# A change to a kernel

A Trainium2 kernel in Tile for eight cores. Each change is traced through the code before it is run; then its result is given, and at the end why.

## The inputs

From the reference program:

~~~python
D_MODEL = 2048
BATCH = 1
SEQ = 512
DEPTH = 1
CHUNK = 64
Q_BLOCK = 128
HEAD_DIM = 128
N_FOX_HEADS = D_MODEL // (2 * HEAD_DIM)
N_RET_HEADS = D_MODEL // (2 * HEAD_DIM)
D_FOX = N_FOX_HEADS * HEAD_DIM
D_RET = N_RET_HEADS * HEAD_DIM
D_MIX = D_FOX + D_RET
D_IN = 3 * D_FOX + N_FOX_HEADS + 4 * D_RET
N_GROUPS = 4
EXPERTS_PER_GROUP = 8
N_EXPERTS = N_GROUPS * EXPERTS_PER_GROUP
TOP_K = 2
D_EXPERT = D_MODEL // 4
MOE_BLOCK = 128
ROPE_BASE = 10000.0
EPS = 1e-6
FORGET_BIAS_INIT = 3.0
kernel_name = "hybrid_fox_retention_hmoe_adaln"
_drawn_inputs = setup_float32
def setup_float32(seed: int = 0) -> dict:
    key = jax.random.key(0)
    ks = jax.random.split(key, 20)
    L, D = DEPTH, D_MODEL
    nrm = jax.random.normal
    return {
        "x": nrm(ks[0], (BATCH, SEQ, D), jnp.float32),
        "c": nrm(ks[1], (BATCH, D), jnp.float32),
        "w_ada": nrm(ks[2], (L, D, 6 * D), jnp.float32) * D ** -0.5,
        "b_ada": 0.02 * nrm(ks[3], (L, 6 * D), jnp.float32),
        "norm1_w": 1.0 + 0.01 * nrm(ks[4], (L, D), jnp.float32),
        "w_in": nrm(ks[5], (L, D, D_IN), jnp.float32) * D ** -0.5,
        "forget_bias": FORGET_BIAS_INIT + 0.1 * nrm(ks[6], (L, N_FOX_HEADS), jnp.float32),
        "q_norm_w": 1.0 + 0.01 * nrm(ks[7], (L, HEAD_DIM), jnp.float32),
        "k_norm_w": 1.0 + 0.01 * nrm(ks[8], (L, HEAD_DIM), jnp.float32),
        "ret_norm_w": 1.0 + 0.01 * nrm(ks[9], (L, D_RET), jnp.float32),
        "w_out": nrm(ks[10], (L, D_MIX, D), jnp.float32) * D_MIX ** -0.5,
        "norm2_w": 1.0 + 0.01 * nrm(ks[11], (L, D), jnp.float32),
        "w_coarse": nrm(ks[12], (L, D, N_GROUPS), jnp.float32) * D ** -0.5,
        "b_coarse": 0.01 * nrm(ks[13], (L, N_GROUPS), jnp.float32),
        "w_fine": nrm(ks[14], (L, N_GROUPS, D, EXPERTS_PER_GROUP), jnp.float32) * D ** -0.5,
        "b_fine": 0.01 * nrm(ks[15], (L, N_GROUPS, EXPERTS_PER_GROUP), jnp.float32),
        "w1": nrm(ks[16], (L, N_EXPERTS, D, D_EXPERT), jnp.float32) * D ** -0.5,
        "w3": nrm(ks[17], (L, N_EXPERTS, D, D_EXPERT), jnp.float32) * D ** -0.5,
        "w2": nrm(ks[18], (L, N_EXPERTS, D_EXPERT, D), jnp.float32) * D_EXPERT ** -0.5,
    }
def setup_float32(seed=0):
    import zlib
    import numpy as np
    out = dict(_drawn_inputs(seed))
    spreads = {}
    factors = {'norm1_w': 4.779,
     'forget_bias': 2.883,
     'q_norm_w': 5.334,
     'k_norm_w': 4.419,
     'ret_norm_w': 3.284,
     'norm2_w': 2.886,
     'b_coarse': 3.705,
     'b_fine': 6.961}
    for name, (base, spread) in spreads.items():
        noise = np.random.default_rng([zlib.crc32(name.encode()), seed]).standard_normal(out[name].shape)
        drawn = base * np.exp(spread * noise) if base else spread * noise
        out[name] = __import__('jax').numpy.asarray(drawn.astype(out[name].dtype))
    for name, factor in factors.items():
        out[name] = (out[name] * factor).astype(out[name].dtype)
    return out
def setup_inputs():
    return {k: jnp.asarray(v).astype(jnp.bfloat16) for k, v in setup_float32(0).items()}
~~~

## The kernel

This version passes the check below.

~~~python
import numpy as np
import ml_dtypes
from contextlib import ExitStack
import concourse.bass as bass
import concourse.tile as tile
from concourse import mybir
from concourse.kernels.custom_comms.mesh import tile_mesh_allgather_device, tile_mesh_alltoall_device
F32 = mybir.dt.float32
BF = mybir.dt.bfloat16
F16 = mybir.dt.float16
AF = mybir.ActivationFunctionType
OP = mybir.AluOpType
AX = mybir.AxisListType
EPS = 1e-6
NEG = -1.0e30
GROUPS = [list(range(8))]
def input_shard_spec():
    return {}
def _consts():
    p = np.arange(128)
    c = {}
    k = np.arange(512)
    c["identb"] = np.eye(128, dtype=ml_dtypes.bfloat16)
    sel = np.zeros((12, 512), np.float32)
    for i in range(12):
        sel[i, (i % 4) * 128:(i % 4 + 1) * 128] = 1.0
    c["pack"] = np.concatenate([
        np.where(p[None, :] > p[:, None], NEG, 0.0),
        (p[:, None] < p[None, :]).astype(np.float32),
        np.broadcast_to(np.arange(1, 257, dtype=np.float32)[None, :], (128, 256)),
        -(p[:, None] <= p[None, :]).astype(np.float32)], 1).astype(ml_dtypes.bfloat16)
    c["selk"] = sel.astype(ml_dtypes.bfloat16)
    pos = np.arange(512, dtype=np.float32)
    theta = (np.float32(10000.0) ** (-np.arange(64, dtype=np.float32) / np.float32(64))).astype(np.float32)
    ang = (pos[:, None] * theta[None, :]).astype(np.float32)
    cs = np.stack([np.cos(ang), np.sin(ang)], 1).astype(np.float32)
    c["cs"] = cs.reshape(4, 128, 2, 64).transpose(1, 0, 2, 3).copy()
    lg = np.log(1.0 - 2.0 ** (-5.0 - np.arange(8)))
    d = k[None, :] - p[:, None]
    dt = np.where(d >= 0, np.exp(lg[:, None, None] * np.maximum(d, 0)) * 128.0 ** -0.5, 0.0)
    c["dt"] = dt.astype(np.float32)
    return c
def kernel(tc, ins, outs):
    nc = tc.nc
    out = outs[0]
    V, S, G, T, SY = nc.vector, nc.scalar, nc.gpsimd, nc.tensor, nc.sync
    PE = mybir.EngineType.PE
    pid = nc.partition_id()
    ds = bass.ds
    C = _consts()
    dc = {n: nc.inline_tensor(a, name="k_" + n) for n, a in C.items()}
    K = 1024
    es = ExitStack()
    with es:
        both = {mybir.EngineType.DVE, mybir.EngineType.Activation}
        keep = es.enter_context(tc.tile_pool(name="keep", bufs=1))
        big = es.enter_context(tc.tile_pool(name="big", bufs=1))
        tmp = es.enter_context(tc.tile_pool(name="tmp", bufs=2))
        ps = es.enter_context(tc.tile_pool(name="ps", bufs=8, space=bass.MemoryType.PSUM))
        es.enter_context(tc.manual_schedule(engines={PE, mybir.EngineType.SP}))
        def PS(shape, dt=F32):
            return ps.tile(shape, dt, name="psb", tag="b")
        def A(name, shape, dt, off):
            return big.tile(shape, dt, name=name, bufs=1, offset=int(off * K))
        def KP(name, shape, dt=F32):
            return keep.tile(shape, dt, name=name)
        def T2(name, shape, dt=F32):
            return tmp.tile(shape, dt, name=name, tag="t2", bufs=4)
        def T1(name, shape, dt=F16):
            return tmp.tile(shape, dt, name=name, tag="t1", bufs=6)
        epsc = KP("epsc", [128, 1])
        V.memset(epsc[:], EPS)
        def rsqrt(o, i, n):
            S.activation(o, i, AF.Ln, scale=1.0 / n, bias=epsc[:])
            S.activation(o, o, AF.Exp, scale=-0.5)
        stream = []
        def load(o, i, depth=3):
            d = SY.dma_start(o, i)
            if depth is None:
                return
            if len(stream) >= depth:
                tc.add_manual_dep(d.ins, stream[-depth].ins.name,
                                  mybir.DependencyInfo(mybir.DependencyClass.Sync, mybir.DependencyReason.DATA),
                                  reason="bounded number of loads in flight")
            stream.append(d)
        S.preload_act_table_set("natural_log_exp_and_others")
        vt = KP("vt", [128, 128], BF)
        ct = KP("ct", [128, 16], BF)
        ident = KP("ident", [128, 128], BF)
        fb = KP("fb", [128, 1], BF)
        qkr = KP("qkr", [128, 3, 128], BF)
        ba = ins["b_ada"][0].rearrange("(j c) -> j c", j=6)[:, ds(pid * 256, 256)]
        SY.dma_start(ident[:], dc["identb"][:, :])
        S.dma_start(ct[:], ins["c"][0].rearrange("(p k) -> p k", p=128))
        S.dma_start(vt[0:16, :], ins["norm1_w"][0].rearrange("(k p) -> k p", p=128))
        S.dma_start(vt[32:44, :], ba.rearrange("j (h p) -> j h p", p=128))
        S.dma_start(vt[16:32, :], ins["norm2_w"][0].rearrange("(k p) -> k p", p=128))
        wa_src = ins["w_ada"][0].rearrange("(p k) c -> p k c", k=16)
        wa = {}
        def load_ada(j, off, depth=3):
            wa[j] = A("wa%d" % j, [128, 16, 256], BF, off)
            for q in range(2):
                load(wa[j][:, q * 8:q * 8 + 8, :], wa_src[:, q * 8:q * 8 + 8, ds(pid * 256 + j * 2048, 256)], depth)
        xn = A("xn", [128, 4, 2048], BF, 0)
        x_src = ins["x"][0].rearrange("(t p) d -> p t d", p=128)
        load_ada(1, 96, 3)
        load_ada(0, 104, 3)
        for t in range(4):
            load(xn[:, t, :], x_src[:, t, :])
        win = [A("win%d" % i, [128, 16, 128], BF, 64 + 4 * i) for i in range(7)]
        wf = KP("wf", [128, 16, 8], BF)
        pack = KP("pack", [128, 640], BF)
        selk = KP("selk", [12, 512], BF)
        maskn, tri, iota, ntri = pack[:, 0:128], pack[:, 128:256], pack[:, 256:512], pack[:, 512:640]
        cst = A("cst", [128, 4, 2, 64], F32, 136)
        dtab = A("dtab", [128, 512], F32, 140)
        win_src = ins["w_in"][0].rearrange("(k p) c -> p k c", p=128)
        segs = dict(qa=0, ka=1024, va=2048, qb=3080, kb=4104, vb=5128, gb=6152)
        order = ["qa", "ka", "va", "qb", "kb", "gb", "vb"]
        for i, sname in enumerate(order):
            load(win[i][:], win_src[:, :, ds(pid * 128 + segs[sname], 128)])
            if i == 1:
                load(wf[:], win_src[:, :, 3072:3080], None)
                load(pack[:], dc["pack"][:, :], None)
                load(selk[:], dc["selk"][:, :], None)
                load(fb[:], ins["forget_bias"][0][ds(pid, 1)].partition_broadcast(128), None)
                load(qkr[:, 2, :], ins["ret_norm_w"][0][ds(pid * 128, 128)].partition_broadcast(128), None)
            if i == 0:
                load(qkr[:, 0, :], ins["q_norm_w"][0].partition_broadcast(128), None)
                load(qkr[:, 1, :], ins["k_norm_w"][0].partition_broadcast(128), None)
            if i == 3:
                load(cst[:], dc["cs"][:, :, :, :], None)
            if i == 4:
                load(dtab[:], dc["dt"][:, :, :][ds(pid, 1)].rearrange("o p q -> (o p) q"), None)
        wrb = KP("wrb", [128, 2, 36], BF)
        brow = KP("brow", [128, 36], BF)
        load_ada(4, 48)
        load(wrb[:, :, 0:4], ins["w_coarse"][0][ds(pid * 256, 256), :].rearrange("(h p) e -> p h e", p=128), None)
        load_ada(3, 56)
        for h in range(2):
            load(wrb[:, h, 4:36].rearrange("p (g e) -> p g e", g=4),
                 ins["w_fine"][0][:, ds(pid * 256 + h * 128, 128), :].rearrange("g p e -> p g e"), None)
        load(brow[:, 0:4], ins["b_coarse"][0].partition_broadcast(128), None)
        load(brow[:, 4:36], ins["b_fine"][0].rearrange("g e -> (g e)").partition_broadcast(128), None)
        load_ada(2, 112)
        load_ada(5, 120)
        wout = A("wout", [128, 16, 256], BF, 128)
        wo_src = ins["w_out"][0].rearrange("(k p) c -> p k c", p=128)
        for q in range(2):
            load(wout[:, q * 8:q * 8 + 8, :], wo_src[:, q * 8:q * 8 + 8, ds(pid * 256, 256)])
        wz = KP("wz", [128, 512], BF)
        V.memset(wz[:], 0.0)
        ones = KP("ones", [128, 128], BF)
        V.memset(ones[:], 1.0)
        nonef = KP("nonef", [128, 128])
        V.memset(nonef[:], -1.0)
        onef = KP("onef", [128, 1])
        V.memset(onef[:], 1.0)
        wts = []
        SLOT = [96, 16, 0, 64, 48, 80, 32]
        for e in range(4):
            for nm in ("w1", "w3", "w2"):
                i = len(wts)
                rows = 16 if nm != "w2" else 4
                cols = 512 if nm != "w2" else 2048
                wts.append(A("x%d" % i, [128, rows, cols], BF, SLOT[i % 7]))
        def load_w(i):
            e, nm = i // 3, ("w1", "w3", "w2")[i % 3]
            w = wts[i]
            src = ins[nm][0][ds(pid * 4 + e, 1)].rearrange("o (k p) f -> p (o k) f", p=128)
            for q in range(4):
                if nm == "w2":
                    load(w[:, :, q * 512:(q + 1) * 512], src[:, :, q * 512:(q + 1) * 512])
                else:
                    load(w[:, q * 4:(q + 1) * 4, :], src[:, q * 4:(q + 1) * 4, :])
        def warm(n):
            wp = PS([128, 512])
            for _ in range(n):
                T.matmul(wp[:], wz[:, 0:128], wz[:], start=True, stop=True)
        pv = PS([128, 64], BF)
        T.transpose(pv[:, 0:44], vt[0:44, :], ident[0:44, 0:44])
        vec = KP("vec", [128, 64])
        V.tensor_copy(vec[:, 0:44], pv[:, 0:44])
        ce = KP("ce", [128, 16])
        S.activation(ce[:], ct[:], AF.Exp, scale=-1.0)
        V.tensor_scalar(ce[:], ce[:], 1.0, None, OP.add)
        V.reciprocal(ce[:], ce[:])
        V.tensor_tensor(ce[:], ce[:], ct[:], OP.mult)
        chl = KP("chl", [128, 16, 2], BF)
        V.tensor_copy(chl[:, :, 0], ce[:])
        V.tensor_tensor(chl[:, :, 1], ce[:], chl[:, :, 0], OP.subtract)
        i16 = KP("i16", [128, 128], F16)
        V.tensor_copy(i16[:], ident[:])
        identf = KP("identf", [128, 128])
        V.tensor_copy(identf[:], ident[:])
        mods = KP("mods", [128, 6, 2])
        m2 = KP("m2", [128, 6, 2])
        def ada(js):
            pm = PS([128, 6, 2, 2])
            for a, j in enumerate(js):
                for h in range(2):
                    for k in range(16):
                        T.matmul(pm[:, a, h, :], wa[j][:, k, h * 128:(h + 1) * 128], chl[:, k, :],
                                 start=(k == 0), stop=(k == 15))
            for a, j in enumerate(js):
                V.tensor_reduce(m2[:, j, :], pm[:, a, :, :], AX.X, OP.add)
                V.tensor_tensor(mods[:, j, :], m2[:, j, :], vec[:, 32 + 2 * j:34 + 2 * j], OP.add)
        ada([1, 0])
        ev1 = KP("ev1", [128, 8, 4])
        snd1 = KP("snd1", [128, 4])
        V.tensor_copy(snd1[:], mods[:, 0:2, :].rearrange("p j h -> p (j h)"))
        tile_mesh_allgather_device(tc, ev1[:], snd1[:], "R p f -> S p R f", replica_groups=GROUPS, stream="1")
        a1 = KP("a1", [128, 8, 2])
        ssq = KP("ssq", [128, 8])
        rstd = KP("rstd", [128, 4])
        junk = A("junk", [128, 2, 2048], BF, 144)
        xh = A("xh", [128, 4, 2048], F16, 16)
        h1 = A("h1", [128, 16, 512], F16, 32)
        xo = A("xo", [128, 4, 256], BF, 160)
        xoT = KP("xoT", [128, 2, 512], BF)
        warm(8)
        xm = ExitStack()
        xm.enter_context(tc.manual_schedule(engines=both))
        for t in range(5):
            if t < 4:
                S.activation(junk[:, 0, 0:1280], xn[:, t, 0:1280], AF.Square, accum_out=ssq[:, t:t + 1])
                V.tensor_tensor_reduce(junk[:, 1, 0:768], xn[:, t, 1280:2048], xn[:, t, 1280:2048], 1.0, 0.0,
                                       OP.mult, OP.add, ssq[:, 4 + t:5 + t])
            if t > 0:
                V.tensor_scalar(xh[:, t - 1, :], xn[:, t - 1, :], rstd[:, t - 1:t], None, OP.mult)
            if t < 4:
                V.tensor_tensor(ssq[:, t:t + 1], ssq[:, t:t + 1], ssq[:, 4 + t:5 + t], OP.add)
                rsqrt(rstd[:, t:t + 1], ssq[:, t:t + 1], 2048.0)
        V.scalar_tensor_tensor(a1[:], ev1[:, :, 2:4], 1.0, vec[:, 0:16].rearrange("p (r h) -> p r h", h=2), OP.add, OP.mult)
        for t in range(4):
            G.tensor_copy(xo[:, t, :], xn[:, t, ds(pid * 256, 256)])
        for hf in range(2):
            for kk in range(8):
                px = PS([128, 2, 256], F16)
                for k in range(2):
                    for t in range(2):
                        c0 = (kk * 2 + k) * 128
                        T.transpose(px[:, k, t * 128:(t + 1) * 128], xh[:, hf * 2 + t, c0:c0 + 128], i16[:])
                for k2 in range(2):
                    k = kk * 2 + k2
                    sc, sh = a1[:, k // 2, k % 2:k % 2 + 1], ev1[:, k // 2, k % 2:k % 2 + 1]
                    o = h1[:, k, hf * 256:hf * 256 + 256]
                    if kk in (1, 4, 6):
                        S.activation(o, px[:, k2, :], AF.Identity, scale=sc, bias=sh)
                    else:
                        V.tensor_scalar(o, px[:, k2, :], sc, sh, OP.mult, OP.add)
            if hf == 0:
                warm(4)
        xm.close()
        va = KP("va", [128, 4, 128], F16)
        vb = KP("vb", [128, 4, 128], F16)
        wsg = KP("wsg", [128, 4, 128])
        qT = KP("qT", [128, 512], F16)
        kT = KP("kT", [128, 512], F16)
        qbT = KP("qbT", [128, 512], F16)
        kbT = KP("kbT", [128, 512], F16)
        wrow = KP("wrow", [128, 128])
        def seg(w, n=128):
            z = PS([128, 4, n])
            for t in range(4):
                for k in range(16):
                    T.matmul(z[:, t, :], h1[:, k, t * 128:(t + 1) * 128], w[:, k, 0:n], start=(k == 0), stop=(k == 15))
            return z
        def flip(nat, dst):
            pt = PS([128, 512], F16)
            for t in range(4):
                T.transpose(pt[:, t * 128:(t + 1) * 128], nat[:, t, :], i16[:])
            S.copy(dst, pt[:])
        def ssum(z, sname):
            sq = T2("sq_" + sname, [128, 4, 128])
            S.activation(sq[:], z[:], AF.Square)
            ss = tmp.tile([128, 4], F32, name="ss")
            V.tensor_reduce(ss[:], sq[:], AX.X, OP.add)
            rsqrt(ss[:], ss[:], 128.0)
            return ss
        def rope(z):
            co = cst[:, :, 0, :].unsqueeze(2).to_broadcast([128, 4, 2, 64])
            si = cst[:, :, 1, :].unsqueeze(2).to_broadcast([128, 4, 2, 64])
            zz = z[:].rearrange("p t (h c) -> p t h c", h=2)
            r1 = T2("r1", [128, 4, 2, 64])
            r2 = T2("r2", [128, 4, 2, 64])
            V.tensor_tensor(r1[:], zz, co, OP.mult)
            V.tensor_tensor(r2[:], zz, si, OP.mult)
            nat = T1("natr", [128, 4, 128])
            V.tensor_tensor(nat[:, :, 0:64], r1[:, :, 0, :], r2[:, :, 1, :], OP.subtract)
            V.tensor_tensor(nat[:, :, 64:128], r1[:, :, 1, :], r2[:, :, 0, :], OP.add)
            return nat
        zq = seg(win[0])
        sq_ = ssum(zq, "q")
        V.scalar_tensor_tensor(wrow[:], qkr[:, 0, :], 128.0 ** -0.5, qkr[:, 1, :], OP.mult, OP.mult)
        qn = T1("qn", [128, 4, 128])
        for t in range(4):
            V.scalar_tensor_tensor(qn[:, t, :], zq[:, t, :], sq_[:, t:t + 1], wrow[:], OP.mult, OP.mult)
        for h in range(2):
            px = PS([128, 512], BF)
            for t in range(4):
                T.transpose(px[:, t * 128:(t + 1) * 128], xo[:, t, h * 128:(h + 1) * 128], ident[:])
            S.copy(xoT[:, h, :], px[:])
        zk = seg(win[1])
        sk_ = ssum(zk, "k")
        kn = T1("kn", [128, 4, 128])
        V.tensor_tensor(kn[:], zk[:], sk_[:].unsqueeze(2).to_broadcast([128, 4, 128]), OP.mult)
        zf = seg(wf, 8)
        ntrf = KP("ntrf", [128, 128])
        V.tensor_copy(ntrf[:], ntri)
        fbf = KP("fbf", [128, 1])
        V.tensor_copy(fbf[:], fb[:])
        fz = KP("fz", [128, 4])
        V.tensor_scalar(fz[:], zf[:, :, ds(pid, 1)].rearrange("p t o -> p (t o)"), fbf[:], None, OP.add)
        na = KP("na", [128, 4])
        V.scalar_tensor_tensor(na[:], fz[:], -1.0, fz[:], OP.mult, OP.min)
        S.activation(na[:], na[:], AF.Exp)
        S.activation(na[:], na[:], AF.Ln, bias=1.0)
        lf = KP("lf", [128, 4])
        V.scalar_tensor_tensor(lf[:], fz[:], 0.0, na[:], OP.min, OP.subtract)
        flip(qn, qT[:])
        zv = seg(win[2])
        S.copy(va[:], zv[:])
        flip(kn, kT[:])
        pc = PS([128, 4])
        T.matmul(pc[:], ntrf[:], lf[:], start=True, stop=False, skip_group_check=True)
        for d in range(1, 4):
            T.matmul(pc[:, d:4], nonef[:], lf[:, 0:4 - d], start=False, stop=(d == 3), skip_group_check=True)
        n3 = KP("n3", [128, 3, 4], BF)
        cr = KP("cr", [128, 4])
        V.tensor_copy(cr[:], pc[:])
        V.tensor_copy(n3[:, 0, :], cr[:])
        V.tensor_tensor(cr[:], cr[:], n3[:, 0, :], OP.subtract)
        V.tensor_copy(n3[:, 1, :], cr[:])
        V.tensor_tensor(cr[:], cr[:], n3[:, 1, :], OP.subtract)
        V.tensor_copy(n3[:, 2, :], cr[:])
        pcT = PS([12, 128], BF)
        T.transpose(pcT[:], n3[:].rearrange("p a b -> p (a b)"), ident[:])
        cT = KP("cT", [12, 128], BF)
        V.tensor_copy(cT[:], pcT[:])
        mineF = KP("mineF", [128, 512], F16)
        mineR = KP("mineR", [128, 512], F16)
        phs = []
        def fox_scores(t):
            n = (t + 1) * 128
            sp = PS([128, 512])
            T.matmul(sp[:, 0:n], qT[:, t * 128:n], kT[:, 0:n], start=True, stop=False, skip_group_check=True)
            T.matmul(sp[:, t * 128:n], ident[:], maskn, start=False, stop=False, skip_group_check=True)
            for k in range(t + 1):
                T.matmul(sp[:, k * 128:(k + 1) * 128], selk[:, k * 128:(k + 1) * 128], cT[:],
                         start=False, stop=(k == t), skip_group_check=True)
            mx = tmp.tile([128, 1], F32, name="mx", bufs=4)
            V.tensor_reduce(mx[:], sp[:, 0:n], AX.X, OP.max, negate=True)
            ph = T1("ph", [128, 512])
            l = tmp.tile([128, 1], F32, name="l", bufs=4)
            S.activation(ph[:, 0:n], sp[:, 0:n], AF.Exp, bias=mx[:], accum_out=l[:])
            V.reciprocal(l[:], l[:])
            V.tensor_scalar(ph[:, 0:n], ph[:, 0:n], l[:], None, OP.mult)
            phs.append(ph)
        pts = {}
        def fox_T(t):
            pp = PS([128, 4, 128], F16)
            for k in range(t + 1):
                T.transpose(pp[:, k, :], phs[t][:, k * 128:(k + 1) * 128], i16[:])
            pts[t] = T1("pTt", [128, 4, 128])
            S.copy(pts[t][:, 0:t + 1, :], pp[:, 0:t + 1, :])
        def fox_PV(t):
            po = PS([128, 128])
            for k in range(t + 1):
                T.matmul(po[:], va[:, k, :], pts[t][:, k, :], start=(k == 0), stop=(k == t))
            V.tensor_copy(mineF[:, t * 128:(t + 1) * 128], po[:])
        zqb = seg(win[3])
        for t in range(4):
            fox_scores(t)
        zkb = seg(win[4])
        qbn = rope(zqb)
        for t in range(4):
            fox_T(t)
        for t in range(4):
            fox_PV(t)
        evF = A("evF", [128, 8, 512], F16, 144)
        tile_mesh_allgather_device(tc, evF[:], mineF[:], "R p f -> S p R f", replica_groups=GROUPS, stream="F")
        kbn = rope(zkb)
        flip(qbn, qbT[:])
        zg = seg(win[5])
        eg = T2("eg", [128, 4, 128])
        V.tensor_scalar(eg[:], zg[:], -1.0, 40.0, OP.mult, OP.min)
        S.activation(eg[:], eg[:], AF.Exp)
        S.activation(eg[:], eg[:], AF.Ln, bias=1.0)
        S.activation(eg[:], eg[:], AF.Exp, scale=-1.0)
        V.tensor_tensor(wsg[:], zg[:], eg[:], OP.mult)
        V.tensor_tensor(wsg[:], wsg[:], qkr[:, 2, :].unsqueeze(1).to_broadcast([128, 4, 128]), OP.mult)
        flip(kbn, kbT[:])
        PTr = A("PTr", [128, 4, 512], F16, 160)
        for k in range(4):
            st = PS([128, 512])
            n = 512 - 128 * k
            T.matmul(st[:, 0:n], kbT[:, k * 128:(k + 1) * 128], qbT[:, k * 128:512], start=True, stop=True)
            V.tensor_tensor(PTr[:, k, k * 128:512], st[:, 0:n], dtab[:, 0:n], OP.mult)
        zvb = seg(win[6])
        S.copy(vb[:], zvb[:])
        po = PS([128, 4, 128])
        for t in range(4):
            for k in range(t + 1):
                T.matmul(po[:, t, :], PTr[:, k, t * 128:(t + 1) * 128], vb[:, k, :], start=(k == 0), stop=(k == t))
        so_ = ssum(po, "o")
        ob = T1("ob", [128, 4, 128])
        for t in range(4):
            V.scalar_tensor_tensor(ob[:, t, :], po[:, t, :], so_[:, t:t + 1], wsg[:, t, :], OP.mult, OP.mult)
        ada([4, 3])
        flip(ob, mineR[:])
        evR = A("evR", [128, 8, 512], F16, 152)
        tile_mesh_allgather_device(tc, evR[:], mineR[:], "R p f -> S p R f", replica_groups=GROUPS, stream="R")
        pms = [PS([128, 512]) for _ in range(2)]
        ada([2, 5])
        for h in range(2):
            for r in range(8):
                T.matmul(pms[h][:], wout[:, r, h * 128:(h + 1) * 128], evF[:, r, :], start=(r == 0), stop=False)
        a2o = KP("a2o", [128, 2])
        V.scalar_tensor_tensor(a2o[:], mods[:, 4, :], 1.0, vec[:, ds(pid * 2 + 16, 2)], OP.add, OP.mult)
        wrp = KP("wrp", [128, 2, 36])
        wrf = KP("wrf", [128, 2, 36])
        sh2b = T2("sh2b", [128, 2, 128])
        for h in range(2):
            V.tensor_scalar(wrp[:, h, :], wrb[:, h, :], a2o[:, h:h + 1], None, OP.mult)
            V.tensor_copy(wrf[:, h, :], wrb[:, h, :])
            V.tensor_copy(sh2b[:, h, :], mods[:, 3, h:h + 1].to_broadcast([128, 128]))
        pg = PS([128, 36])
        for h in range(2):
            T.matmul(pg[:], sh2b[:, h, :], wrf[:, h, :], start=(h == 0), stop=(h == 1))
        snd3 = KP("snd3", [128, 190])
        V.tensor_copy(snd3[:, 148:154], mods[:, 3:6, :].rearrange("p j h -> p (j h)"))
        V.tensor_copy(snd3[:, 154:190], pg[:, 0:36])
        warm(2)
        for i in range(7):
            load_w(i)
        x1T = A("x1T", [128, 2, 512], F32, 136)
        sqT = A("sqT", [128, 2, 512], BF, 140)
        x1b = A("x1b", [128, 2, 512], BF, 160)
        x1s = A("x1s", [128, 4, 256], BF, 162)
        for h in range(2):
            for r in range(8):
                T.matmul(pms[h][:], wout[:, 8 + r, h * 128:(h + 1) * 128], evR[:, r, :], start=False, stop=(r == 7))
            V.scalar_tensor_tensor(x1T[:, h, :], pms[h][:], mods[:, 2, h:h + 1], xoT[:, h, :], OP.mult, OP.add)
            S.activation(sqT[:, h, :], x1T[:, h, :], AF.Square)
            V.tensor_copy(x1b[:, h, :], x1T[:, h, :])
        pl = PS([128, 4, 37])
        for h in range(2):
            for t in range(4):
                T.matmul(pl[:, t, 0:36], x1T[:, h, t * 128:(t + 1) * 128], wrp[:, h, :],
                         start=(h == 0 and t == 0), stop=(h == 1), skip_group_check=True)
        for h in range(2):
            for t in range(4):
                T.matmul(pl[:, t, 36:37], sqT[:, h, t * 128:(t + 1) * 128], ones[:, 0:1],
                         start=False, stop=(h == 1), skip_group_check=True)
        V.tensor_copy(snd3[:, 0:148], pl[:].rearrange("p a b -> p (a b)"))
        ev3 = A("ev3", [128, 8, 190], F32, 144)
        tile_mesh_allgather_device(tc, ev3[:], snd3[:], "R p f -> S p R f", replica_groups=GROUPS, stream="3")
        pxb = PS([128, 4, 256], BF)
        for t in range(4):
            for h in range(2):
                T.transpose(pxb[:, t, h * 128:(h + 1) * 128], x1b[:, h, t * 128:(t + 1) * 128], ident[:])
        S.copy(x1s[:], pxb[:])
        xall = A("xall", [128, 8, 1024], BF, 112)
        tile_mesh_allgather_device(tc, xall[:], x1s[:].rearrange("p t c -> p (t c)"), "R p f -> S p R f", replica_groups=GROUPS, stream="x")
        dyn = [PS([128, 4, 128]) for _ in range(6)]
        for d in dyn:
            V.memset(d[:], 0.0)
        dyn_i = [0]
        def DB():
            dyn_i[0] += 1
            return dyn[dyn_i[0] % 6]
        es.enter_context(tc.manual_schedule(engines=both))
        lsum = KP("lsum", [128, 148])
        V.tensor_reduce(lsum[:], ev3[:, :, 0:148].rearrange("p r f -> p f r"), AX.X, OP.add)
        bias = KP("bias", [128, 36])
        V.tensor_reduce(bias[:], ev3[:, :, 154:190].rearrange("p r f -> p f r"), AX.X, OP.add)
        V.tensor_tensor(bias[:], bias[:], brow[:], OP.add)
        ev2 = KP("ev2", [128, 8, 6])
        V.tensor_copy(ev2[:], ev3[:, :, 148:154])
        g2c = KP("g2c", [128, 8, 2])
        V.tensor_copy(g2c[:], ev2[:, :, 4:6])
        a2 = KP("a2", [128, 8, 2])
        V.scalar_tensor_tensor(a2[:], ev2[:, :, 2:4], 1.0, vec[:, 16:32].rearrange("p (r h) -> p r h", h=2), OP.add, OP.mult)
        l4 = lsum[:].rearrange("p (t f) -> p t f", t=4)
        rs2 = KP("rs2", [128, 4])
        rsqrt(rs2[:], l4[:, :, 36], 2048.0)
        lg = KP("lg", [128, 4, 36])
        for t in range(4):
            V.scalar_tensor_tensor(lg[:, t, :], l4[:, t, 0:36], rs2[:, t:t + 1], bias[:], OP.mult, OP.add)
        cm = KP("cm", [128, 4])
        V.tensor_reduce(cm[:], lg[:, :, 0:4], AX.X, OP.max)
        dcx = KP("dcx", [128, 4, 4])
        V.tensor_tensor(dcx[:], lg[:, :, 0:4], cm[:].unsqueeze(2).to_broadcast([128, 4, 4]), OP.subtract)
        gneg = KP("gneg", [128, 4, 4])
        V.tensor_scalar(gneg[:], dcx[:], 0.0, NEG, OP.is_lt, OP.mult)
        fm = KP("fm", [128, 4, 32])
        V.tensor_tensor(fm[:].rearrange("p t (g e) -> p t g e", g=4), lg[:, :, 4:36].rearrange("p t (g e) -> p t g e", g=4),
                        gneg[:].unsqueeze(3).to_broadcast([128, 4, 4, 8]), OP.add)
        t1 = KP("t1", [128, 4])
        V.tensor_reduce(t1[:], fm[:], AX.X, OP.max)
        k1 = KP("k1", [128, 4, 32])
        V.tensor_tensor(k1[:], fm[:], t1[:].unsqueeze(2).to_broadcast([128, 4, 32]), OP.is_equal)
        fm2 = KP("fm2", [128, 4, 32])
        V.scalar_tensor_tensor(fm2[:], k1[:], 2 * NEG, fm[:], OP.mult, OP.add)
        t2_ = KP("t2_", [128, 4])
        V.tensor_reduce(t2_[:], fm2[:], AX.X, OP.max)
        ecx = KP("ecx", [128, 4, 4])
        S.activation(ecx[:], dcx[:], AF.Exp)
        pgr = KP("pgr", [128, 4])
        ed = KP("ed", [128, 4])
        V.tensor_tensor(ed[:], t2_[:], t1[:], OP.subtract)
        S.activation(ed[:], ed[:], AF.Exp)
        sil = KP("sil", [128, 4])
        S.activation(sil[:], ed[:], AF.Silu)
        k2 = KP("k2", [128, 4, 32])
        V.tensor_tensor(k2[:], fm2[:], t2_[:].unsqueeze(2).to_broadcast([128, 4, 32]), OP.is_equal)
        k1o, k2o = k1[:, :, ds(pid * 4, 4)], k2[:, :, ds(pid * 4, 4)]
        sel = KP("sel", [128, 4, 4], BF)
        V.tensor_tensor(sel[:], k1o, k2o, OP.add)
        ssel = KP("ssel", [128, 4], BF)
        with nc.allow_low_precision("small whole numbers are exact in bf16"):
            V.tensor_reduce(ssel[:], sel[:].rearrange("p t e -> p e t"), AX.X, OP.add)
        warm(26)
        pp_ = PS([128, 32])
        s2 = sel[:].rearrange("p t e -> p (t e)")
        T.matmul(pp_[:, 0:16], tri, s2, start=True, stop=False, skip_group_check=True)
        for d in range(1, 4):
            T.matmul(pp_[:, 4 * d:16], ones[:], s2[:, 0:16 - 4 * d], start=False, stop=(d == 3), skip_group_check=True)
        T.matmul(pp_[:, 16:20], ones[:], ssel[:], start=True, stop=True, skip_group_check=True)
        for d in range(1, 4):
            T.matmul(pp_[:, 20 + d:24], ones[:], ssel[:, 0:4 - d], start=(d == 1), stop=(d == 3), skip_group_check=True)
        warm(8)
        pos1 = KP("pos1", [128, 4, 4])
        V.tensor_scalar(pos1[:].rearrange("p t e -> p (t e)"), pp_[:, 0:16], 1.0, None, OP.add)
        cntf = KP("cntf", [128, 8])
        V.memset(cntf[:, 4:5], 0.0)
        V.tensor_scalar(cntf[:, 0:4], pp_[:, 16:20], 1.0, 128.0, OP.max, OP.min)
        V.tensor_scalar(cntf[:, 5:8], pp_[:, 21:24], 0.0, 256.0, OP.max, OP.min)
        V.tensor_scalar(cntf[:, 7:8], cntf[:, 7:8], 128.0, None, OP.max)
        cnt = KP("cnt", [128, 8], mybir.dt.int32)
        V.tensor_copy(cnt[:], cntf[:])
        srs = KP("srs", [128, 4, 4])
        V.tensor_tensor(srs[:], sel[:], rs2[:].unsqueeze(2).to_broadcast([128, 4, 4]), OP.mult)
        nsrs = KP("nsrs", [128, 4])
        V.tensor_scalar(nsrs[:], srs[:, :, 3], -1.0, None, OP.mult)
        Gm = A("Gm", [128, 4, 4, 128], BF, 156)
        Sg = A("Sg", [128, 4, 256], BF, 152)
        ST = A("ST", [128, 2, 512], BF, 160)
        XG = A("XG", [128, 16, 4, 128], BF, 128)
        YT = A("YT", [128, 16, 384], BF, 112)
        Y = A("Y", [128, 2, 2048], BF, 144)
        for t in range(4):
            for e in range(4):
                if e == 3:
                    ga = T1("ga", [128, 128], F32)
                    S.activation(ga[:], iota[:, 0:128], AF.Abs, scale=-1.0, bias=pos1[:, t, e:e + 1])
                    S.activation(Gm[:, t, e, :], ga[:], AF.Relu, scale=nsrs[:, t:t + 1], bias=srs[:, t, e:e + 1])
                else:
                    V.tensor_scalar(Gm[:, t, e, :], iota[:, 0:128], pos1[:, t, e:e + 1], srs[:, t, e:e + 1], OP.is_equal, OP.mult)
        safe = "the vector engine clamps every value before it is stored"
        def regs(eng, a, b, lo, hi):
            return nc.values_load_multi_w_load_instructions(
                cnt[0:1, a:b], engines=[eng], min_val=lo, max_val=hi,
                skip_runtime_bounds_check_because=safe)[1]
        n_pe = regs(PE, 0, 4, 1, 128)
        s_v = regs(mybir.EngineType.DVE, 4, 7, 0, 256)
        s_s = regs(mybir.EngineType.Activation, 7, 8, 128, 256)
        RE = [T.shape_register(e) for e in range(4)]
        for e in range(4):
            T.move_shape([RE[e]], [[(1, n_pe[e])]])
        def first(k, m_, w, p_):
            for m in range(4):
                T.matmul(p_[:, m, :].shape_from_register(RE[m_]), w[:, k, m * 128:(m + 1) * 128],
                         XG[:, k, m_, :].shape_from_register(RE[m_]),
                         start=(k == 0 and m == 0), stop=(k == 15), skip_group_check=True)
        V.tensor_reduce(pgr[:], ecx[:], AX.X, OP.add)
        gd = KP("gd", [128, 4])
        V.scalar_tensor_tensor(gd[:], ed[:], 1.0, pgr[:], OP.add, OP.mult)
        V.reciprocal(gd[:], gd[:])
        V.tensor_tensor(ed[:], ed[:], gd[:], OP.mult)
        gp1 = KP("gp1", [128, 4, 4])
        u1 = KP("u1", [128, 4, 4])
        u2 = KP("u2", [128, 4, 4])
        g1p = KP("g1p", [128, 4])
        g2p = KP("g2p", [128, 4])
        V.tensor_tensor(gp1[:], pos1[:], cntf[:, 4:8].unsqueeze(1).to_broadcast([128, 4, 4]), OP.add)
        V.tensor_tensor(u1[:], k1o, gp1[:], OP.mult)
        V.tensor_tensor(u2[:], k2o, gp1[:], OP.mult)
        V.tensor_reduce(g1p[:], u1[:], AX.X, OP.add)
        V.tensor_reduce(g2p[:], u2[:], AX.X, OP.add)
        def gates(t, part):
            if part == 0:
                V.tensor_scalar(Sg[:, t, :], iota, g1p[:, t:t + 1], gd[:, t:t + 1], OP.is_equal, OP.mult)
            if part == 1:
                gbt[t] = T1("gb", [128, 256], BF)
                V.tensor_scalar(gbt[t][:], iota, g2p[:, t:t + 1], ed[:, t:t + 1], OP.is_equal, OP.mult)
            if part == 2:
                V.tensor_tensor(Sg[:, t, :], Sg[:, t, :], gbt[t][:], OP.add)
        gbt = {}
        acc0 = [dyn[4], dyn[5]]
        for k in range(18):
            if k < 16:
                px = dyn[k % 4]
                for t in range(4):
                    for e in range(4):
                        T.matmul(px[:, e, :].shape_from_register(RE[e]),
                                 xall[:, k // 2, t * 256 + (k % 2) * 128:t * 256 + (k % 2) * 128 + 128],
                                 Gm[:, t, e, :].shape_from_register(RE[e]), start=(t == 0 and e == 0), stop=(t == 3), skip_group_check=True)
                sc, sh = a2[:, k // 2, k % 2:k % 2 + 1], ev2[:, k // 2, k % 2:k % 2 + 1]
                if k % 2:
                    S.activation(XG[:, k, :, :], px[:], AF.Identity, scale=sc, bias=sh)
                else:
                    V.tensor_scalar(XG[:, k, :, :], px[:], sc, sh, OP.mult, OP.add)
                gates(k // 4, k % 4)
            if k >= 2:
                first(k - 2, 0, wts[0], acc0[0])
                first(k - 2, 0, wts[1], acc0[1])
        x1o = A("x1o", [128, 4, 256], BF, 158)
        for q in range(4):
            G.tensor_copy(x1o[:, q, :], xall[:, ds(2 * q + pid % 2, 1), ds(pid // 2 * 256, 256)].rearrange("p o c -> p (o c)"))
        g2s = g2c[:].rearrange("p r h -> p (r h)")
        Pf = A("Pf", [128, 3, 2048], F32, 80)
        Pb = A("Pb", [128, 2048], BF, 104)
        PY = [A("PY%d" % q, [128, 8, 256], BF, 32 + 4 * q) for q in range(4)]
        RY = [A("RY%d" % q, [128, 8, 256], BF, 16 + 4 * q) for q in range(4)]
        FA = [A("FA%d" % q, [128, 8, 256], BF, 128 + 4 * q) for q in range(4)]
        fin = [A("fin%d" % q, [128, 256], BF, 156 + q * 0.5) for q in range(4)]
        def hidden(e):
            if e == 0:
                pa, pb = acc0
            else:
                pa, pb = DB(), DB()
                for w, p_ in ((wts[3 * e], pa), (wts[3 * e + 1], pb)):
                    for k in range(16):
                        first(k, e, w, p_)
                        if e == 3 and k % 4 == 3 and (k < 15 or w is wts[9]):
                            warm(2)
            sa = T2("sa", [128, 4, 128])
            S.activation(sa[:], pa[:], AF.Silu)
            hid = T1("hid", [128, 4, 128], BF)
            V.tensor_tensor(hid[:], sa[:], pb[:], OP.mult)
            return hid
        def wide(e, q):
            py = DB()
            for j in range(4):
                cb = q * 4 + j
                for m in range(4):
                    T.matmul(py[:, j, :].shape_from_register(RE[e]), wts[3 * e + 2][:, m, cb * 128:(cb + 1) * 128],
                             hids[e][:, m, :].shape_from_register(RE[e]), start=(m == 0), stop=(m == 3))
            if e == 3:
                for j in range(4):
                    cb = q * 4 + j
                    S.activation(YT[:, cb, ds(s_s[0], 128)], py[:, j, :], AF.Identity, scale=g2s[:, cb:cb + 1])
            else:
                V.tensor_tensor(YT[:, q * 4:q * 4 + 4, ds(s_v[e], 128)], py[:],
                                g2s[:, q * 4:q * 4 + 4].unsqueeze(2).to_broadcast([128, 4, 128]), OP.mult)
        def turn(b, q):
            pt = PS([128, 512], BF)
            for j in range(4):
                T.transpose(pt[:, j * 128:(j + 1) * 128], YT[:, q * 4 + j, b * 128:(b + 1) * 128], ident[:])
            S.copy(Y[:, b, q * 512:(q + 1) * 512], pt[:])
        def pre(q):
            cs = slice(q * 512, q * 512 + 512)
            for t in range(4):
                pd = DB()[:].rearrange("p a b -> p (a b)")
                T.matmul(pd, ST[:, 0, t * 128:(t + 1) * 128], Y[:, 0, cs], start=True, stop=True)
                if t == 3:
                    S.copy(Pb[:, cs], pd)
                else:
                    (S.copy if t == 1 else V.tensor_copy)(Pf[:, t, cs], pd)
        def combine(q):
            cs = slice(q * 512, q * 512 + 512)
            for t in (0, 3, 1, 2):
                pd = DB()[:].rearrange("p a b -> p (a b)")
                o = PY[q][:, t * 2:t * 2 + 2, :].rearrange("p s c -> p (s c)")
                T.matmul(pd, ST[:, 1, t * 128:(t + 1) * 128], Y[:, 1, cs], start=True, stop=(t < 3))
                if t == 3:
                    T.matmul(pd, ident[:], Pb[:, cs], start=False, stop=True)
                    S.copy(o, pd)
                else:
                    V.tensor_tensor(o, pd, Pf[:, t, cs], OP.add)
            tile_mesh_alltoall_device(tc, RY[q][:], PY[q][:], "R p S f -> S p R f", replica_groups=GROUPS, stream="y%d" % q)
        def total(q):
            pf_ = PS([128, 256])
            for r in range(8):
                T.matmul(pf_[:], ident[:], RY[q][:, r, :], start=(r == 0), stop=False)
            T.matmul(pf_[:], ident[:], x1o[:, q, :], start=False, stop=True)
            V.tensor_copy(fin[q][:], pf_[:])
            tile_mesh_allgather_device(tc, FA[q][:], fin[q][:], "R p f -> S p R f", replica_groups=GROUPS, stream="f%d" % q)
            (SY if q % 2 else S).dma_start(
                out[0].rearrange("(t p) (q c) -> q p t c", p=128, q=4)[q],
                FA[q][:].rearrange("p (t h) c -> p t (h c)", t=4))
        hids = {0: hidden(0)}
        load_w(7)
        load_w(8)
        hids[1] = hidden(1)
        for q in range(4):
            wide(0, q)
        load_w(9)
        load_w(10)
        load_w(11)
        for x in range(2):
            pst = PS([128, 512], BF)
            for t in range(4):
                T.transpose(pst[:, t * 128:(t + 1) * 128], Sg[:, t, x * 128:(x + 1) * 128], ident[:])
            S.copy(ST[:, x, :], pst[:])
        for q in range(4):
            wide(1, q)
        hids[2] = hidden(2)
        for q in range(4):
            wide(2, q)
            if q > 0:
                turn(0, q - 1)
            if q > 1:
                pre(q - 2)
        turn(0, 3)
        pre(2)
        pre(3)
        hids[3] = hidden(3)
        wide(3, 0)
        warm(1)
        wide(3, 1)
        turn(1, 0)
        for q in range(4):
            if q < 2:
                wide(3, q + 2)
            if q < 3:
                turn(1, q + 1)
            combine(q)
        for q in range(4):
            total(q)
~~~

## The check

Each version is built for the chip and then run in the instruction-level simulator with its race detector on. The run must end, and the outputs must be finite and agree with the reference within bounds. A version can fail by a data race, a semaphore race, a deadlock, NaN or inf, wrong values, a read of memory that it has not written, or a refusal by the build. The simulator fills memory that was never written with NaN and refuses most reads of bytes that still belong to an earlier tile. Tile gives a tile its slot at its first write; tiles of one tag take their slots in the order in which the code first writes them, while other ready work may be reordered; a deadlock over slots is found when the kernel is built.

## Change 1, to the kernel above

~~~diff
--- before.py
+++ after.py
@@ -255,10 +255,10 @@
         va = KP("va", [128, 4, 128], F16)
         vb = KP("vb", [128, 4, 128], F16)
         wsg = KP("wsg", [128, 4, 128])
-        qT = KP("qT", [128, 512], F16)
-        kT = KP("kT", [128, 512], F16)
-        qbT = KP("qbT", [128, 512], F16)
-        kbT = KP("kbT", [128, 512], F16)
+        qT = A("qT", [128, 512], F16, 92)
+        kT = A("kT", [128, 512], F16, 93)
+        qbT = A("qbT", [128, 512], F16, 94)
+        kbT = A("kbT", [128, 512], F16, 95)
         wrow = KP("wrow", [128, 128])
         def seg(w, n=128):
             z = PS([128, 4, n])
@@ -338,8 +338,8 @@
         T.transpose(pcT[:], n3[:].rearrange("p a b -> p (a b)"), ident[:])
         cT = KP("cT", [12, 128], BF)
         V.tensor_copy(cT[:], pcT[:])
-        mineF = KP("mineF", [128, 512], F16)
-        mineR = KP("mineR", [128, 512], F16)
+        mineF = A("mineF", [128, 512], F16, 142)
+        mineR = A("mineR", [128, 512], F16, 143)
         phs = []
         def fox_scores(t):
             n = (t + 1) * 128
@@ -544,12 +544,12 @@
         V.tensor_tensor(srs[:], sel[:], rs2[:].unsqueeze(2).to_broadcast([128, 4, 4]), OP.mult)
         nsrs = KP("nsrs", [128, 4])
         V.tensor_scalar(nsrs[:], srs[:, :, 3], -1.0, None, OP.mult)
-        Gm = A("Gm", [128, 4, 4, 128], BF, 156)
-        Sg = A("Sg", [128, 4, 256], BF, 152)
-        ST = A("ST", [128, 2, 512], BF, 160)
+        Gm = A("Gm", [128, 4, 4, 128], BF, 150)
+        Sg = A("Sg", [128, 4, 256], BF, 156)
+        ST = KP("ST", [128, 2, 512], BF)
         XG = A("XG", [128, 16, 4, 128], BF, 128)
-        YT = A("YT", [128, 16, 384], BF, 112)
-        Y = A("Y", [128, 2, 2048], BF, 144)
+        YT = A("YT", [128, 16, 384], BF, 144)
+        Y = A("Y", [128, 2, 2048], BF, 156)
         for t in range(4):
             for e in range(4):
                 if e == 3:
@@ -580,6 +580,25 @@
         V.reciprocal(gd[:], gd[:])
         V.tensor_tensor(ed[:], ed[:], gd[:], OP.mult)
         gp1 = KP("gp1", [128, 4, 4])
+        flag = KP("flag", [128, 4])
+        V.tensor_reduce(flag[:, 0:1], pp_[:, 16:20], AX.X, OP.max)
+        V.tensor_scalar(flag[:, 0:1], flag[:, 0:1], 128.5, None, OP.is_gt)
+        V.tensor_scalar(flag[:, 1:2], pp_[:, 23:24], 128.0, None, OP.max)
+        V.tensor_tensor(flag[:, 1:2], flag[:, 1:2], pp_[:, 19:20], OP.add)
+        V.tensor_scalar(flag[:, 1:2], flag[:, 1:2], 256.5, None, OP.is_gt)
+        V.tensor_tensor(flag[:, 2:3], flag[:, 0:1], flag[:, 1:2], OP.max)
+        V.tensor_scalar(flag[:, 3:4], flag[:, 2:3], -1.0, 1.0, OP.mult, OP.add)
+        flagi = KP("flagi", [128, 1], mybir.dt.int32)
+        V.tensor_copy(flagi[:], flag[:, 2:3])
+        gate = KP("gate", [128, 4, 4])
+        gat2 = KP("gat2", [128, 4, 4])
+        V.tensor_tensor(gate[:], k1o, gd[:].unsqueeze(2).to_broadcast([128, 4, 4]), OP.mult)
+        V.tensor_tensor(gat2[:], k2o, ed[:].unsqueeze(2).to_broadcast([128, 4, 4]), OP.mult)
+        V.tensor_tensor(gate[:], gate[:], gat2[:], OP.add)
+        gdz = KP("gdz", [128, 4])
+        edz = KP("edz", [128, 4])
+        V.tensor_scalar(gdz[:], gd[:], flag[:, 3:4], None, OP.mult)
+        V.tensor_scalar(edz[:], ed[:], flag[:, 3:4], None, OP.mult)
         u1 = KP("u1", [128, 4, 4])
         u2 = KP("u2", [128, 4, 4])
         g1p = KP("g1p", [128, 4])
@@ -591,10 +610,10 @@
         V.tensor_reduce(g2p[:], u2[:], AX.X, OP.add)
         def gates(t, part):
             if part == 0:
-                V.tensor_scalar(Sg[:, t, :], iota, g1p[:, t:t + 1], gd[:, t:t + 1], OP.is_equal, OP.mult)
+                V.tensor_scalar(Sg[:, t, :], iota, g1p[:, t:t + 1], gdz[:, t:t + 1], OP.is_equal, OP.mult)
             if part == 1:
                 gbt[t] = T1("gb", [128, 256], BF)
-                V.tensor_scalar(gbt[t][:], iota, g2p[:, t:t + 1], ed[:, t:t + 1], OP.is_equal, OP.mult)
+                V.tensor_scalar(gbt[t][:], iota, g2p[:, t:t + 1], edz[:, t:t + 1], OP.is_equal, OP.mult)
             if part == 2:
                 V.tensor_tensor(Sg[:, t, :], Sg[:, t, :], gbt[t][:], OP.add)
         gbt = {}
@@ -616,7 +635,7 @@
             if k >= 2:
                 first(k - 2, 0, wts[0], acc0[0])
                 first(k - 2, 0, wts[1], acc0[1])
-        x1o = A("x1o", [128, 4, 256], BF, 158)
+        x1o = KP("x1o", [128, 4, 256], BF)
         for q in range(4):
             G.tensor_copy(x1o[:, q, :], xall[:, ds(2 * q + pid % 2, 1), ds(pid // 2 * 256, 256)].rearrange("p o c -> p (o c)"))
         g2s = g2c[:].rearrange("p r h -> p (r h)")
@@ -625,7 +644,7 @@
         PY = [A("PY%d" % q, [128, 8, 256], BF, 32 + 4 * q) for q in range(4)]
         RY = [A("RY%d" % q, [128, 8, 256], BF, 16 + 4 * q) for q in range(4)]
         FA = [A("FA%d" % q, [128, 8, 256], BF, 128 + 4 * q) for q in range(4)]
-        fin = [A("fin%d" % q, [128, 256], BF, 156 + q * 0.5) for q in range(4)]
+        fin = [KP("fin%d" % q, [128, 256], BF) for q in range(4)]
         def hidden(e):
             if e == 0:
                 pa, pb = acc0
@@ -681,6 +700,52 @@
                 else:
                     V.tensor_tensor(o, pd, Pf[:, t, cs], OP.add)
             tile_mesh_alltoall_device(tc, RY[q][:], PY[q][:], "R p S f -> S p R f", replica_groups=GROUPS, stream="y%d" % q)
+        def everything():
+            h2T = XG[:].rearrange("p k e n -> p k (e n)")
+            flat = [PY[i][:].rearrange("p s c -> p (s c)") for i in range(4)]
+            sw = [flat[i].rearrange("p (k f) -> p k f", k=16) for i in range(2)]
+            sw2 = flat[2].rearrange("p (m c) -> p m c", m=4)
+            sh = flat[3].rearrange("p (m c) -> p m c", m=4)
+            dg = [Y[:, 1, t * 128:(t + 1) * 128] for t in range(4)]
+            yt = Y[:, 1, 512:1024]
+            sa = Y[:, 1, 1024:1536]
+            pt = PS([128, 4, 128], BF)
+            def FB():
+                return DB()[:].rearrange("p a b -> p (a b)")
+            for t in range(4):
+                V.tensor_scalar(dg[t], ident[:], rs2[:, t:t + 1], None, OP.mult)
+            for k in range(16):
+                px = FB()
+                for t in range(4):
+                    T.matmul(px[:, t * 128:(t + 1) * 128],
+                             xall[:, k // 2, t * 256 + (k % 2) * 128:t * 256 + (k % 2) * 128 + 128], dg[t], start=True, stop=True)
+                V.tensor_scalar(h2T[:, k, :], px, a2[:, k // 2, k % 2:k % 2 + 1], ev2[:, k // 2, k % 2:k % 2 + 1], OP.mult, OP.add)
+            for e in range(4):
+                def src(nm):
+                    return ins[nm][0][ds(pid * 4 + e, 1)].rearrange("o (k p) f -> p (o k) f", p=128)
+                for m in range(4):
+                    pp2 = []
+                    for i, nm in enumerate(("w1", "w3")):
+                        SY.dma_start(sw[i], src(nm)[:, :, m * 128:(m + 1) * 128])
+                        p2 = FB()
+                        for k in range(16):
+                            T.matmul(p2, sw[i][:, k, :], h2T[:, k, :], start=(k == 0), stop=(k == 15))
+                        pp2.append(p2)
+                    S.activation(sa, pp2[0], AF.Silu)
+                    V.tensor_tensor(sh[:, m, :], sa, pp2[1], OP.mult)
+                for q in range(4):
+                    SY.dma_start(sw2, src("w2")[:, :, q * 512:(q + 1) * 512])
+                    for j in range(4):
+                        cb = q * 4 + j
+                        p2 = FB()
+                        for m in range(4):
+                            T.matmul(p2, sw2[:, m, j * 128:(j + 1) * 128], sh[:, m, :], start=(m == 0), stop=(m == 3))
+                        S.activation(yt, p2, AF.Identity, scale=g2s[:, cb:cb + 1])
+                        for t in range(4):
+                            T.transpose(pt[:, t, :], yt[:, t * 128:(t + 1) * 128], ident[:])
+                        for t in range(4):
+                            o = Pb[:, cb * 128:(cb + 1) * 128] if t == 3 else Pf[:, t, cb * 128:(cb + 1) * 128]
+                            V.scalar_tensor_tensor(o, pt[:, t, :], gate[:, t, e:e + 1], o, OP.mult, OP.add)
         def total(q):
             pf_ = PS([128, 256])
             for r in range(8):
@@ -717,16 +782,18 @@
         turn(0, 3)
         pre(2)
         pre(3)
+        full = nc.values_load(flagi[0:1, 0:1], engines=(PE, mybir.EngineType.DVE, mybir.EngineType.Activation, mybir.EngineType.SP), min_val=0, max_val=1,
+                              skip_runtime_bounds_check_because="the vector engine wrote 0 or 1")
+        with tc.If(full != 0):
+            everything()
         hids[3] = hidden(3)
-        wide(3, 0)
-        warm(1)
-        wide(3, 1)
-        turn(1, 0)
-        for q in range(4):
-            if q < 2:
-                wide(3, q + 2)
-            if q < 3:
-                turn(1, q + 1)
-            combine(q)
+        for f, x in ((wide, 0), (warm, 1), (wide, 1), (turn, 0), (turn, 1), (combine, 0), (wide, 2), (combine, 1), (wide, 3), (turn, 2),
+                     (combine, 2), (turn, 3), (combine, 3)):
+            if f is wide:
+                wide(3, x)
+            elif f is turn:
+                turn(1, x)
+            else:
+                f(x)
         for q in range(4):
             total(q)
~~~

### Trace

1. Hunks, in order.
 - H1: `qT`, `kT`, `qbT`, `kbT` go from `keep` to `big` at 92, 93, 94, 95 KiB.
 - H2: `mineF`, `mineR` go to `big` at 142 and 143.
 - H3: `Gm` 156→150, `Sg` 152→156, `ST` to `keep`, `YT` 112→144, `Y` 144→156.
 - H4: new `flag`, `flagi`, `gate`, `gat2`, `gdz`, `edz`, with later reads of PSUM tile `pp_`.
 - H5: `gates` multiplies by `gdz`/`edz`.
 - H6, H7: `x1o` and `fin` go to `keep`.
 - H8: new `everything()` using `XG`, `PY`, `Y`, `Pf`, `Pb`, `xall`, the `dyn` banks and one `pt`.
 - H9: `tc.If(full != 0)` before `hidden(3)`; a new order of `wide`/`turn`/`combine`.

2. H1 ranges. Each tile is 512 × 2 = 1 KiB, so 92–96. `win[6]` is 64+24 = 88 to 92, and `wa1` starts at 96. Does anything else use 92–96? `wts[5]` (slot 80, 16 KiB) covers 80–96. It is written by `load_w(5)`, issued after the last reader in program order, the matmul `kbT[:, k * 128:(k + 1) * 128]`. That load already waited for `win[6]`, read later still by `seg(win[6])`. None of the `kbT` work needs a later load on SP, so no cycle arises.

3. H2 ranges. 142–144 lies above `dtab` (140–142) and `sqT` (140–142), and below `junk`/`evF` (144). The next owner is `XG`, 16·4·128·2 = 16 KiB, 128–144. `mineF` and `mineR` are read by the "F" and "R" all-gathers. Could `XG` be written while a send still reads? The body of `tile_mesh_allgather_device` is not printed. It is handed `mineF[:]` as a tile operand, so the release of `mineF` depends on that accessor. What completion the helper attaches is unseen; the printed lines show no gap.

4. H3, around 144–164.
 - `ev3`: 8·190·4 = 6080 bytes from 147456, ending at 153536. `Gm` begins at 150·1024 = 153600, clear by 64 bytes, and runs to 154 KiB. It covers old `evF` (144–152) and `evR` (152–160), both consumed by the `pms` matmuls before.
 - `Sg`: 2 KiB, 156–158, also inside old `evR`.
 - `YT`: 16·384·2 = 12 KiB, 144–156, over `ev3` and `Gm`. Its first write is `wide(0, 0)`, after `hidden(1)`. The last `Gm` reader is the k = 15 gather matmul; `ev3` was last read by `V.tensor_copy(ev2[:], ev3[:, :, 148:154])`. Both precede.
 - `Y`: 8 KiB, 156–164, over `Sg`, `x1b`, `x1s`. Is `Sg` still needed when `Y` is written? The `ST` loop reads `Sg` in its transposes, before `wide(1, q)`; `turn(0, 0)` writes `Y` only in the `wide(2, q)` loop. `x1s` is the source of the "x" all-gather, the same question as step 3.

5. Does `xall` now survive? `YT` no longer lies on 112–128, and `Pf` (80–104) and `Pb` (104–108) stop below it, so `everything()` can read it. `x1o` also reads it, before.

6. Space. `big` ends at 164 KiB as before: 167936 bytes. `tmp`: t2 4·2048, t1 6·1024, `ss` 2·32, `mx` and `l` 8·32: 14656. `keep`, each tile rounded to 32 bytes: the unchanged tiles come to about 21280; `ST`, `x1o`, four `fin` add 6144; `flag` 32, `flagi` 32, `gate` 64, `gat2` 64, `gdz` 32, `edz` 32 add 256. That is 27680. Total 210272 against about 208 KiB. The six tiles removed from `keep` were also 6144 bytes, so the growth is 256 bytes. It fits.

7. H4 operands. `V.tensor_tensor(flag[:, 1:2], flag[:, 1:2], pp_[:, 19:20], OP.add)` has one PSUM tensor input; the Trainium skill's PSUM page allows VectorE at most one. Is `pp_` still held? The eight slots are six `dyn`, `pp_` and `warm(8)`'s tile. The next `PS` is `pst`, well after the flag reads in the code, and the vector queue is in manual order. Columns 16–19 and 23 are written by the `ones` matmuls. `gate` reads `gd` after `V.reciprocal` and `ed` after its multiplication; `gdz` and `edz` exist before `gates` is called.

8. Which way does the branch go? `flag` is 1 if a count exceeds 128, or max(sum of the first three, 128) plus the fourth exceeds 256. In those cases the version before would have dropped tokens from its 128-wide experts or 256-wide `Sg`; it passes, so the inputs very probably give 0 on each core. Then 1 − 0 = 1, and `gdz` = `gd`, `edz` = `ed` exactly.

9. If it is taken, does the arithmetic hold? `Sg` is zero, so `ST` is zero and `pre` leaves zeros in `Pf`/`Pb`, to which gated expert outputs are added. `XG` is overwritten with finite data, so `hidden(3)` stays finite and is multiplied by zero. For k = 0, `px` = `xall` chunk transposed times diag(`rs2`), then `a2` and `ev2`, the same normalisation as the gather. `sw` is 16·128 = 2048 elements, exactly one `PY`; `sh` and `sw2` are 4·512. Consistent.

10. The `If`. `everything()` issues on PE, DVE, ACT and SP, and `full` is loaded for precisely these four. `flagi` is written by DVE before. `PY` (32–48) lies on `wts[6]`, last read in `hidden(2)`; its first writing line is now inside the block. If the branch is skipped, is the write in `combine(0)` still ordered? The vector write of `o` waits for PE's `pd` matmul, issued after `hidden(2)` on PE; matmuls complete in program order by the TensorE page, so the order stands independently. How the builder balances counts across an untaken branch is not printed; `If` is a supported construct scheduled as a unit.

11. Banks. `everything()` takes 16 + 4·(8+16) = 112 `DB()` calls; 112 mod 6 = 4, so later banks shift by four. All six `dyn` were memset and hold finite values, so stale columns stay finite. `pt` takes one of the two free slots after `turn(0, 3)`; no tile that it waits for needs it. No slot cycle.

12. H9 order: wide 0, warm, wide 1, turn 0, turn 1, combine 0, wide 2, combine 1, wide 3, turn 2, combine 2, turn 3, combine 3. Each `turn(1, q)` follows `wide(3, q)`: q=2 after wide 2, q=3 after wide 3. Each `combine(q)` follows its `turn`. `Y[:, 1, cs]` is thus always written first. The all-to-all calls keep the order y0 to y3 on every core.

13. H6, H7. `x1o` and `fin` are written by the same lines as before and no longer share bytes with anything; this removes overlap with the new `Y`.

14. Weighing. No placement overlaps a live tile, the operands are legal, the space fits and the new tail order keeps its dependences. The riskiest new access is the write of `PY` in `combine` after a skipped block that holds its first write; `V.tensor_tensor(o, pd, Pf[:, t, cs], OP.add)` is ordered through `pd`. Residual risk lies in the builder's handling of the `If` and in reuse of send buffers. The forecast is a pass.

Verdict before the run: it passes the check (chance of passing: 75 in 100).

### Result

The version passed the check.

## Why change 1 passed

A near version deadlocked:

~~~text
concourse.bass_interp.DeadlockException: Deadlock detected!
Tile psb_2764 (needed by I-2750, BassTileConditionalBlock from kernel.py::783) is waiting for a slot of tag 'b' of pool 'ps' (bufs=8); only 6 of that tag's slots are held (by psb_1531, psb_1532, psb_1533, psb_1534, psb_1535, psb_1536), but this control-flow block can't start until as many are free as its body uses.
If the tiles on a line above must be live at the same time, raise bufs= for their tag or give some of them another tag.
~~~

From that version to this one (the hunks that bear on the fault; 2 others are left out):

~~~diff
--- before.py
+++ after.py
@@ -701,17 +702,23 @@
             tile_mesh_alltoall_device(tc, RY[q][:], PY[q][:], "R p S f -> S p R f", replica_groups=GROUPS, stream="y%d" % q)
         def everything():
-            h2T = A("h2T", [128, 16, 512], BF, 128)
-            sw = [A("sw%d" % i, [128, 16, 128], BF, 32 + 4 * i) for i in range(2)]
-            sw2 = A("sw2", [128, 4, 512], BF, 40)
-            sh = A("shid", [128, 4, 512], BF, 44)
-            dg = [T1("dg", [128, 128], BF) for _ in range(4)]
+            h2T = XG[:].rearrange("p k e n -> p k (e n)")
+            flat = [PY[i][:].rearrange("p s c -> p (s c)") for i in range(4)]
+            sw = [flat[i].rearrange("p (k f) -> p k f", k=16) for i in range(2)]
+            sw2 = flat[2].rearrange("p (m c) -> p m c", m=4)
+            sh = flat[3].rearrange("p (m c) -> p m c", m=4)
+            dg = [Y[:, 1, t * 128:(t + 1) * 128] for t in range(4)]
+            yt = Y[:, 1, 512:1024]
+            sa = Y[:, 1, 1024:1536]
+            pt = PS([128, 4, 128], BF)
+            def FB():
+                return DB()[:].rearrange("p a b -> p (a b)")
             for t in range(4):
-                V.tensor_scalar(dg[t][:], ident[:], rs2[:, t:t + 1], None, OP.mult)
+                V.tensor_scalar(dg[t], ident[:], rs2[:, t:t + 1], None, OP.mult)
             for k in range(16):
-                px = PS([128, 512])
+                px = FB()
                 for t in range(4):
                     T.matmul(px[:, t * 128:(t + 1) * 128],
-                             xall[:, k // 2, t * 256 + (k % 2) * 128:t * 256 + (k % 2) * 128 + 128], dg[t][:], start=True, stop=True)
-                V.tensor_scalar(h2T[:, k, :], px[:], a2[:, k // 2, k % 2:k % 2 + 1], ev2[:, k // 2, k % 2:k % 2 + 1], OP.mult, OP.add)
+                             xall[:, k // 2, t * 256 + (k % 2) * 128:t * 256 + (k % 2) * 128 + 128], dg[t], start=True, stop=True)
+                V.tensor_scalar(h2T[:, k, :], px, a2[:, k // 2, k % 2:k % 2 + 1], ev2[:, k // 2, k % 2:k % 2 + 1], OP.mult, OP.add)
             for e in range(4):
                 def src(nm):
@@ -720,22 +727,19 @@
                     pp2 = []
                     for i, nm in enumerate(("w1", "w3")):
-                        S.dma_start(sw[i][:], src(nm)[:, :, m * 128:(m + 1) * 128])
-                        p2 = PS([128, 512])
+                        SY.dma_start(sw[i], src(nm)[:, :, m * 128:(m + 1) * 128])
+                        p2 = FB()
                         for k in range(16):
-                            T.matmul(p2[:], sw[i][:, k, :], h2T[:, k, :], start=(k == 0), stop=(k == 15))
+                            T.matmul(p2, sw[i][:, k, :], h2T[:, k, :], start=(k == 0), stop=(k == 15))
                         pp2.append(p2)
-                    sa = T2("sa", [128, 512])
-                    S.activation(sa[:], pp2[0][:], AF.Silu)
-                    V.tensor_tensor(sh[:, m, :], sa[:], pp2[1][:], OP.mult)
+                    S.activation(sa, pp2[0], AF.Silu)
+                    V.tensor_tensor(sh[:, m, :], sa, pp2[1], OP.mult)
                 for q in range(4):
-                    S.dma_start(sw2[:], src("w2")[:, :, q * 512:(q + 1) * 512])
+                    SY.dma_start(sw2, src("w2")[:, :, q * 512:(q + 1) * 512])
                     for j in range(4):
                         cb = q * 4 + j
-                        p2 = PS([128, 512])
+                        p2 = FB()
                         for m in range(4):
-                            T.matmul(p2[:], sw2[:, m, j * 128:(j + 1) * 128], sh[:, m, :], start=(m == 0), stop=(m == 3))
-                        yt = T1("yt", [128, 512], BF)
-                        S.activation(yt[:], p2[:], AF.Identity, scale=g2s[:, cb:cb + 1])
-                        pt = PS([128, 4, 128], BF)
+                            T.matmul(p2, sw2[:, m, j * 128:(j + 1) * 128], sh[:, m, :], start=(m == 0), stop=(m == 3))
+                        S.activation(yt, p2, AF.Identity, scale=g2s[:, cb:cb + 1])
                         for t in range(4):
                             T.transpose(pt[:, t, :], yt[:, t * 128:(t + 1) * 128], ident[:])
~~~

The easiest place to break is the new `with tc.If(full != 0):`, because it stands where the six `dyn` tiles are live and hold six of the eight slots of tag `b`. The near version's message states the rule: a control-flow block "can't start until as many are free as its body uses". That version took `px`, both `p2` and `pt` from `PS` inside the block. Two slots were free and the body needed more, while `dyn` is still used by `hidden(3)` and `combine` after the block, so `psb_1531` to `psb_1536` could not be given up first.

In this version every product inside `everything()` goes through `return DB()[:].rearrange("p a b -> p (a b)")`, which reuses the six banks already held. The only new slot is `pt = PS([128, 4, 128], BF)`, taken once outside the loops. Six held plus one needed is seven of eight.

The scratch also needs no new placement: `h2T` is a view of `XG`, the weights are views of `PY`, and `dg`, `yt` and `sa` are parts of `Y[:, 1, ...]`. Their earlier readers come first in the code: `hidden(2)` for `XG` itself and for `wts[6]` under `PY`. The half `Y[:, 1, ...]` is 160 to 164 KiB, so under it lie `x1b`, read by the `pxb` transposes, and `x1s`, sent by the "x" all-gather; `Sg` at 156 to 158 lies under `Y[:, 0, ...]`. `turn(1, q)` then rewrites each slice of `Y[:, 1, ...]` before `combine(q)` reads it.

The trace in hindsight. The forecast was right. Step 11 decided it: it counted 112 `DB()` calls, six banks and one new `pt` in two free slots. It did so without the whole-block reservation rule, which the message states.

Step 10's doubt about the builder's handling of the `If` and step 3's doubt about reuse of `mineF` and `mineR` rested on code that is not printed; the pass settles both for the builder and the simulator, not for a chip. Step 8 inferred from the passing version that `flag` is 0. No printed line shows which way the branch went; if that inference holds, the arithmetic inside `everything()` in step 9 was not run and the pass does not test it.

To carry over. When a change puts a conditional block where long-lived tiles hold most slots of a tag, count the slots of that tag that the block's whole body needs against those free when it starts, since they must all be free then; views of tiles already held need none.
